# A change to a kernel

A Trainium2 kernel in raw Bass. Each change is traced through the code before it is run; then its result is given, and at the end why.

## The inputs

From the reference program:

~~~python
D_MODEL = 1024
BATCH = 1
SEQ = 256
DEPTH = 1
D_RNN = D_MODEL
N_RNN_BLOCKS = 8
RNN_BLOCK = D_RNN // N_RNN_BLOCKS
RNN_CONV_W = 4
LRU_C = 8.0
D_CONF = D_MODEL
CONF_CONV_W = 31
N_GROUPS = 4
EXPERTS_PER_GROUP = 8
N_EXPERTS = N_GROUPS * EXPERTS_PER_GROUP
TOP_K_IN_GROUP = 2
D_EXPERT = 256
RMS_EPS = 1e-6
LN_EPS = 1e-5
SPLITS = (D_RNN, 2 * D_RNN, 2 * D_RNN + D_CONF, 2 * D_RNN + 2 * D_CONF,
          2 * D_RNN + 2 * D_CONF + D_MODEL)
D_IN_PROJ = 2 * D_RNN + 2 * D_CONF + 2 * D_MODEL
kernel_name = "hawk_conformer_hmoe_block"
_drawn_inputs = setup_inputs
def setup_inputs(seed: int = 0) -> dict:
    key = jax.random.key(seed)
    ks = jax.random.split(key, 24)
    f32 = jnp.float32
    L = DEPTH
    def nrm(k, shape, scale):
        return jax.random.normal(k, shape, f32) * scale
    a0 = jax.random.uniform(ks[6], (L, D_RNN), f32, 0.9, 0.999)
    return {
        "x": jax.random.normal(ks[0], (BATCH, SEQ, D_MODEL), f32),
        "g_mix": 1.0 + nrm(ks[1], (L, D_MODEL), 0.01),
        "w_in": nrm(ks[2], (L, D_MODEL, D_IN_PROJ), D_MODEL ** -0.5),
        "rnn_conv_w": nrm(ks[3], (L, RNN_CONV_W, D_RNN), RNN_CONV_W ** -0.5),
        "rnn_conv_b": nrm(ks[4], (L, D_RNN), 0.01),
        "lru_w_r": nrm(ks[5], (L, N_RNN_BLOCKS, RNN_BLOCK, RNN_BLOCK), RNN_BLOCK ** -0.5),
        "lru_b_r": nrm(ks[7], (L, N_RNN_BLOCKS, RNN_BLOCK), 0.01),
        "lru_w_i": nrm(ks[8], (L, N_RNN_BLOCKS, RNN_BLOCK, RNN_BLOCK), RNN_BLOCK ** -0.5),
        "lru_b_i": nrm(ks[9], (L, N_RNN_BLOCKS, RNN_BLOCK), 0.01),
        "lru_a_param": jnp.log(a0) - jnp.log1p(-a0),
        "w_rnn_out": nrm(ks[10], (L, D_RNN, D_MODEL), D_RNN ** -0.5),
        "conf_conv_w": nrm(ks[11], (L, CONF_CONV_W, D_CONF), CONF_CONV_W ** -0.5),
        "conf_conv_b": nrm(ks[12], (L, D_CONF), 0.01),
        "conf_ln_g": 1.0 + nrm(ks[13], (L, D_CONF), 0.01),
        "conf_ln_b": nrm(ks[14], (L, D_CONF), 0.01),
        "w_conf_out": nrm(ks[15], (L, D_CONF, D_MODEL), D_CONF ** -0.5),
        "w_out": nrm(ks[16], (L, D_MODEL, D_MODEL), D_MODEL ** -0.5),
        "g_ffn": 1.0 + nrm(ks[17], (L, D_MODEL), 0.01),
        "w_group_router": nrm(ks[18], (L, D_MODEL, N_GROUPS), D_MODEL ** -0.5),
        "b_group_router": nrm(ks[19], (L, N_GROUPS), 0.01),
        "w_expert_router": nrm(ks[20], (L, D_MODEL, N_EXPERTS), D_MODEL ** -0.5),
        "b_expert_router": nrm(ks[21], (L, N_EXPERTS), 0.01),
        "w_gate": nrm(ks[22], (L, N_EXPERTS, D_MODEL, D_EXPERT), D_MODEL ** -0.5),
        "w_up": nrm(ks[23], (L, N_EXPERTS, D_MODEL, D_EXPERT), D_MODEL ** -0.5),
        "w_down": nrm(jax.random.fold_in(key, 99), (L, N_EXPERTS, D_EXPERT, D_MODEL), D_EXPERT ** -0.5),
        "g_final": 1.0 + nrm(jax.random.fold_in(key, 100), (D_MODEL,), 0.01),
    }
def setup_inputs(seed=0):
    import zlib
    import numpy as np
    out = dict(_drawn_inputs(seed))
    spreads = {}
    factors = {'g_mix': 12.03,
     'rnn_conv_b': 8.801,
     'lru_b_r': 36.98,
     'lru_b_i': 29.551,
     'conf_ln_g': 200.0,
     'conf_ln_b': 200.0,
     'b_group_router': 21.568,
     'b_expert_router': 64.0,
     'g_final': 181.31,
     'conf_conv_b': 8.0,
     'g_ffn': 8.0}
    for name, (base, spread) in spreads.items():
        noise = np.random.default_rng([zlib.crc32(name.encode()), seed]).standard_normal(out[name].shape)
        drawn = base * np.exp(spread * noise) if base else spread * noise
        out[name] = __import__('jax').numpy.asarray(drawn.astype(out[name].dtype))
    for name, factor in factors.items():
        out[name] = (out[name] * factor).astype(out[name].dtype)
    return out
~~~

## The kernel

This version passes the check below. Parts that the changes do not touch are left out, as marked.

~~~python
from contextlib import ExitStack
import concourse.bass as bass
from concourse import mybir
F32 = mybir.dt.float32
F32R = mybir.dt.float32r
BF16 = mybir.dt.bfloat16
I32 = mybir.dt.int32
ALU = mybir.AluOpType
ACT = mybir.ActivationFunctionType
ENG = mybir.EngineType
AX = mybir.AxisListType.X
P = 128
T = 256
TC = T // P
D = 1024
KC = D // P
CONVW = 31
RNNW = 4
LRU_C = 8.0
RMS_EPS = 1e-6
LN_EPS = 1e-5
# ... lines 22 to 30 left out
PN = PANEL // KC
SEG = D // PN
NMIX = 9 * SEG
UNITS = 6
RING = 8
SPAN = 4
SPAN_UNITS = SPAN * UNITS
EXTRA = 20
# ... lines 39 to 45 stand in the diff
R_GMIX, R_RCB, R_RCW, R_BR, R_BI, R_A, R_CCB, R_LNG, R_LNB, R_GFFN, R_CCW = 0, 1, 2, 6, 7, 8, 9, 10, 11, 12, 13
NROW = R_CCW + CONVW
def bcast(ap, axis, n):
    shape = list(ap.shape)
    shape[axis] = n
    return ap.broadcast_to(shape)
def build(nc, x, g_mix, w_in, rnn_conv_w, rnn_conv_b, lru_w_r, lru_b_r, lru_w_i, lru_b_i, lru_a_param,
          w_rnn_out, conf_conv_w, conf_conv_b, conf_ln_g, conf_ln_b, w_conf_out, w_out, g_ffn,
          w_group_router, b_group_router, w_expert_router, b_expert_router, w_gate, w_up, w_down,
          g_final, out):
    stack = ExitStack()
    mixer_mem = ExitStack()
    def sb(name, shape, dt=F32, where=None):
        return (where or stack).enter_context(nc.sbuf_tensor(name, shape, dt))
    def loop(engine, lo, hi):
        return nc.Fori(lo, hi, engines=(engine,), hint_back_edge=True)
    def sem(name):
        return stack.enter_context(nc.semaphore(name))
    with stack:
        ps = stack.enter_context(nc.psum_tensor("ps", [P, 8, 512], F32))
# ... lines 66 to 68 left out
        with ExitStack() as alias:
            hres = sb("hres", [P, TC, D], F32, alias)
            actT = sb("actT", [P, KC, T], F32, alias)
        extra = sb("extra", [P, 2, PANEL])
        par = sb("par", [P, KC, NROW])
        ident = sb("ident", [P, P])
        ones = sb("ones", [P, P])
        tri_b = sb("tri_b", [P, P], BF16)
# ... lines 77 to 83 stand in the diff
        slot_no = sb("slot_no", [P, 1])
        pair_row = sb("pair_row", [QUAD, 2, P], BF16)
        selT = sb("selT", [P, 2, T], F32R)
        wslot = sb("wslot", [P, 2])
        ssp = sb("ssp", [P, TC, SEG])
        u_hi = sb("u_hi", [P, KC, T], F32R, mixer_mem)
        u_lo = sb("u_lo", [P, KC, T], F32R, mixer_mem)
        MIXER = [("bufG", 0), ("cpad", CONVW - 1), ("bufC", 0), ("bufA", RNNW - 1), ("gateA", 0),
                 ("bufB", 0), ("bufD", 0), ("gateB", 0)]
        with ExitStack() as alias:
            bufG, cpad, bufC, bufA, gateA, bufB, bufD, gateB = (
                sb(name, [P, KC, T + pad], F32, alias) for name, pad in MIXER)
        bufG_r, cpad_r, bufC_r, bufA_r, gateA_r, _, _, _ = (
            sb(name + "_r", [P, KC, T + pad], F32R, mixer_mem) for name, pad in MIXER)
        vecs = bufB[0:NROW, 0:4, :].rearrange("p a b -> p (a b)")
        gmix = bufD[0:1, 0:4, :].rearrange("p a b -> p (a b)")
        u_tok = bufC[:, :, :].rearrange("p (t a) b -> p t (a b)", t=TC)
        lruw = gateB[:, :, :].rearrange("p (w a) (h j) -> p w (a h) j", w=2, h=2)
        lsc = sb("lsc", [P, 8, KC], F32, mixer_mem)
        lnw = sb("lnw", [P, 3, T], F32, mixer_mem)
# ... lines 104 to 106 left out
        with ExitStack() as alias:
            hg = sb("hg", [P, TC, D], F32, alias)
        xslot = sb("xslot", [P, KC, QUAD * SLOTS], F32, moe_mem)
        hn_hi = sb("hn_hi", [P, TC, D], F32R, moe_mem)
        hn_lo = sb("hn_lo", [P, TC, D], F32R, moe_mem)
        sel = sb("sel", [P, TC, QUAD * SLOTS], F32R, moe_mem)
        gffn = sb("gffn", [P, D], F32, moe_mem)
        gfin = sb("gfin", [P, D], F32, moe_mem)
        y_hi = sb("y_hi", [P, D], F32R, moe_mem)
        y_lo = sb("y_lo", [P, D], F32R, moe_mem)
# ... lines 117 to 124 left out
        rank_q = sb("rank_q", [QUAD, NQ, T], BF16, moe_mem)
        rankT = sb("rankT", [NE, T], BF16, moe_mem)
        x_in = [sem(f"x_in{tc}") for tc in range(TC)]
# ... lines 128 to 134 stand in the diff
        pe_h_in = sem("pe_h_in")
        out_done = sem("out_done")
        gp_step = sem("gp_step")
# ... lines 138 to 147 left out
        par_ready = sem("par_ready")
# ... lines 149 to 154 left out
        act_split = sem("act_split")
        dve_split = sem("dve_split")
        act_lexp = sem("act_lexp")
# ... lines 158 to 163 stand in the diff
        dve_conv4 = sem("dve_conv4")
        pe_lru = sem("pe_lru")
        act_lru = sem("act_lru")
        dve_lru = sem("dve_lru")
        dve_cmul = sem("dve_cmul")
        dve_conv = sem("dve_conv")
        dve_tap = sem("dve_tap")
# ... lines 171 to 176 stand in the diff
        dve_yb = sem("dve_yb")
        pe_wout = sem("pe_wout")
        dve_h = sem("dve_h")
# ... lines 180 to 222 left out
            return w.rearrange("(k p) n -> p k n", p=P)
        win_v = rows_by_chunk(w_in[0])
        tail_v = [rows_by_chunk(w[0]) for w in (w_rnn_out, w_conf_out, w_out)]
# ... lines 226 to 231 stand in the diff
            return ps[:, 4 + i % 2, j * T:(j + 1) * T]
        def rnn_acc(i, j):
            return ps[:, 4 + i % 2, j * T:(j + 1) * T]
# ... lines 235 to 242 left out
        param_rows = [(R_GMIX, g_mix), (R_CCW, conf_conv_w[0]), (R_RCW, rnn_conv_w[0]), (R_RCB, rnn_conv_b),
                      (R_CCB, conf_conv_b), (R_GFFN, g_ffn),
                      (R_BR, lru_b_r.rearrange("l h j -> l (h j)")),
                      (R_BI, lru_b_i.rearrange("l h j -> l (h j)")), (R_A, lru_a_param),
# ... lines 247 to 250 left out
        def _(sp):
            for tc in range(TC):
                sp.dma_start(hres[:, tc, :], x_v[:, tc, :]).then_inc(x_in[tc], 16)
            def load_unit(g, n, quarters=range(4)):
                pair, part = n % UNITS // 3, n % 3
                dst, full = (extra[:, :, :], extra_full) if n == EXTRA else (unit(n % RING), ex_full[n % RING])
                for quarter in quarters:
                    j, h = quarter // 2, quarter % 2
                    e = g % NQ * QUAD + (2 * pair + j)
                    if part < 2:
                        src = (w_gate, w_up)[h][0, bass.ds(e, 1), :, :].rearrange("a (p k) n -> p (a k) n", p=P)
                        src = src[:, part * KC // 2:(part + 1) * KC // 2, :]
                        d = dst[:, j, h * D:(h + 1) * D].rearrange("p (k n) -> p k n", n=FE)
                    else:
                        src = w_down[0, bass.ds(e, 1), :, :].rearrange("a (f p) n -> p (a f) n", p=P)[:, h, :]
                        d = dst[:, j, h * D:(h + 1) * D]
                    sp.dma_start(d, src).then_inc(full, 16)
            def place_free(first, n):
# ... lines 269 to 272 left out
                if part < 2:
                    sp.wait_ge((pe_gu_half, pe_gu)[part], g * 2 + (pair + 1))
                else:
                    sp.wait_ge(pe_down, g * 2 + (pair + 2))
            order = [(seg, p) for p in range(SEG) for seg in (SEG_CVAL, SEG_CGATE)]
            order += [(seg, p) for seg in (SEG_RNN, SEG_GELU, SEG_GA, SEG_GB, 6, 7, 8) for p in range(SEG)]
            for k in range(NMIX):
                if k >= SEG:
                    sp.wait_ge(pe_chunk, KC + 2 * (k - SEG + 1))
                seg, p = order[k]
                if seg < 6:
                    src = win_v[:, :, seg * D + p * PN: seg * D + (p + 1) * PN]
# ... lines 285 to 291 stand in the diff
                    for w, v in enumerate((lru_w_r, lru_w_i)):
                        sp.dma_start(lruw[:, w, :, :], v[0].rearrange("h i j -> i h j")).then_inc(lruw_in, 16)
                if k == K_GB:
                    sp.dma_start(wrt[:, :, 0:NG], rows_by_chunk(w_group_router[0])).then_inc(router_in, 16)
                    sp.dma_start(wrt[:, :, NG:], rows_by_chunk(w_expert_router[0])).then_inc(router_in, 16)
                    sp.dma_start(brt[:, 0:NG], bcast(b_group_router, 0, P)).then_inc(router_in, 16)
                    sp.dma_start(brt[:, NG:], bcast(b_expert_router, 0, P)).then_inc(router_in, 16)
                if K_RNN <= k < K_GA:
                    load_unit(0, (k - K_RNN) // 4, ((k - K_RNN) % 4,))
                if K_YB <= k < K_WOUT:
# ... lines 302 to 309 stand in the diff
                for s in (HI_SLOT + p, MIX_SLOT + p):
                    load_unit(0, s // 2)
            sp.wait_ge(pe_h_in, 1)
            load_unit(EXTRA // UNITS, EXTRA)
            sp.wait_ge(dve_rankT, 1)
            for q in range(NQ):
                sp.dma_start(rank_q[:, q, :], rankT[q * QUAD:(q + 1) * QUAD, :]).then_inc(rankq_in, 16)
# ... lines 317 to 320 left out
            sp.wait_ge(rounds_ready, 1)
# ... lines 322 to 326 left out
            for tc in range(TC):
                for half in range(2):
                    cols = slice(half * D // 2, (half + 1) * D // 2)
                    sp.wait_ge(dve_out, 2 * tc + half + 1)
                    sp.dma_start(out_v[:, tc, cols], hres[:, tc, cols]).then_inc(out_done, 16)
            sp.wait_ge(out_done, 16 * 2 * TC)
        @block.gpsimd
        def _(gp):
            n = [0]
            def link(ins):
                n[0] += 1
                ins.then_inc(gp_step, 1)
                gp.wait_ge(gp_step, n[0])
            link(gp.memset(ident[:, :], 0.0))
            link(gp.memset(ones[:, :], 1.0))
            link(gp.affine_select(out=ident[:, :], in_=ident[:, :], compare_op=ALU.not_equal, fill=1.0, base=0,
                                  pattern=[[-1, P]], channel_multiplier=1))
# ... lines 344 to 349 stand in the diff
                         allow_small_or_imprecise_dtypes=True))
            link(gp.iota(desc[:, :], pattern=[[-1, NE]], base=NE, channel_multiplier=0,
                         allow_small_or_imprecise_dtypes=True))
            for half in (slice(0, SLOTS), slice(SLOTS, P)):
                link(gp.iota(slot_no[half, :], pattern=[[0, 1]], base=1, channel_multiplier=1,
                             allow_small_or_imprecise_dtypes=True))
            link(gp.tensor_scalar(selT[:, :, :].rearrange("p a (b t) -> p (a b) t", b=TC),
                                  bcast(ones[:, :].rearrange("p (a t) -> p a t", a=1), 1, 2 * TC),
                                  0.0, None, ALU.mult))
            gp.memset(wslot[:, :], 0.0).then_inc(dve_ws, 1)
            gp.wait_ge(dve_ws, 1)
            link(gp.memset(pair_row[:, :, :], 0.0))
            link(gp.affine_select(out=pair_row[:, :, :].rearrange("q a (b s) -> q (a b) s", b=2),
# ... lines 363 to 365 left out
            for k in POOL_LO:
                gp.wait_ge(act_whi, SPLIT.index(k) + 1)
                for part in range(WLO_PARTS):
                    cols = slice(part * PANEL // WLO_PARTS, (part + 1) * PANEL // WLO_PARTS)
                    gp.tensor_tensor(ring_r[:, MIX_SLOT + k % SEG, cols], ring[:, MIX_SLOT + k % SEG, cols],
                                     ring_r[:, HI_SLOT + k % SEG, cols].bitcast(F32), ALU.subtract
                                     ).then_inc(gp_wlo, 1)
        @block.scalar
        def _(act):
            act.dma_start(gmix, g_mix).then_inc(gmix_in, 16)
            def ready(func, n):
                act.activation(stat[:, 16 + n:17 + n], ones[:, 0:1], func)
            act.wait_ge(gp_step, 2)
            ready(ACT.Sqrt, 0)
            for tc in range(TC):
                act.wait_ge(x_in[tc], 16)
                act.activation(gateA[:, 4 * tc:4 * tc + 4, :].rearrange("p a b -> p (a b)"), hres[:, tc, :], ACT.Square,
                               accum_out=stat[:, tc:tc + 1]).then_inc(act_ssq, 1)
                act.wait_ge(dve_var, tc + 1)
                act.activation(stat[:, 4 + tc:5 + tc], stat[:, 2 + tc:3 + tc], ACT.Sqrt).then_inc(act_std, 1)
            for b in range(2):
                act.wait_ge(pe_uT, b + 1)
                act.activation(uT_pair(actT, b), ps[:, 4 + b, :], ACT.Copy).then_inc(act_uT, 1)
            for b in range(4):
# ... lines 390 to 393 left out
                act.activation(uT_pair(u_hi, b), ps[:, 4 + b, :], ACT.Copy).then_inc(act_evac, 2)
            def take_conformer(k):
                if k % 2 and k > 3:
                    act.wait_ge(dve_cmul, k // 2 * 2 - 2)
                for j in range(2):
                    c = k // 2 * 2 + j
                    act.wait_ge(pe_chunk, KC + 2 * k + j + 1)
                    d = cpad[:, c, CONVW - 1:] if k % 2 == 0 else gate_acc(k // 2, j)
                    act.activation(d, ps[:, (2 * k + j) % 4, 0:T], ACT.Copy if k % 2 == 0 else ACT.Sigmoid
                                   ).then_inc(act_evac, 1)
            def weight_hi(k):
                act.wait_ge(mixw_full[k % SEG], 16 * (k // SEG + 1))
                act.activation(ring_r[:, HI_SLOT + k % SEG, :], ring[:, MIX_SLOT + k % SEG, :], ACT.Copy
                               ).then_inc(act_whi, 1)
# ... lines 408 to 412 left out
            def take_ga(p):
                take_panel(K_GA + p, ACT.Sigmoid, gateA)
            def take_gb(p):
                take_panel(K_GB + p, ACT.Sigmoid, gateB)
            def take_ya(p):
                take_panel(K_YA + p, ACT.Copy, bufD)
            for k in SPLIT[:3]:
                weight_hi(k)
            def first_taps(i):
                act.wait_ge(dve_cmul, i * 2 + 2)
                if i >= 2:
                    act.wait_ge(dve_conv, (i - 1) * 2)
                for c in (2 * i, 2 * i + 1):
                    act.activation(conv_acc(i, c % 2), cpad[:, c, 0:T], ACT.Identity, scale=par[:, c, R_CCW:R_CCW + 1],
                                   bias=par[:, c, R_CCB:R_CCB + 1]).then_inc(act_ctap, 1)
            def take_rnn(i):
                for c in (2 * i, 2 * i + 1):
                    act.wait_ge(pe_chunk, 3 * KC + c + 1)
                    act.activation(bufA[:, c, RNNW - 1:], ps[:, c % 4, 0:T], ACT.Copy).then_inc(act_evac, 1)
            def rnn_first_taps(i):
# ... lines 433 to 437 left out
                for c in (2 * i, 2 * i + 1):
                    act.activation(rnn_acc(i, c % 2), bufA[:, c, 0:T], ACT.Identity, scale=par[:, c, R_RCW:R_RCW + 1],
# ... lines 440 to 448 stand in the diff
                elif k < K_GELU:
# ... lines 450 to 461 stand in the diff
                    first_taps(2)
                if k == K_GELU:
# ... lines 464 to 468 left out
            for m in range(2 * KC):
# ... lines 470 to 472 left out
                act.activation((bufC, bufD)[w][:, c, :], ps[:, m % 4, 0:T], ACT.Sigmoid,
                               bias=par[:, c, row:row + 1]).then_inc(act_lru, 1)
            act.wait_ge(dve_lsc, 1)
            act.wait_ge(act_lru, 2 * KC)
            act.wait_ge(dve_conv4, KC)
            for c in range(KC):
                act.activation(bufA[:, c, 0:T], bufC[:, c, :], ACT.Tanh, scale=lsc[:, 7, c:c + 1]
                               ).then_inc(act_lru, 1)
            weight_hi(K_GA + 3)
            take_ga(0)
            for c in range(KC):
                act.wait_ge(act_lru, 2 * KC + c + 1)
                act.activation(bufC[:, c, :], bufC[:, c, :], ACT.Exp, scale=lsc[:, 7, c:c + 1]
                               ).then_inc(act_lru, 1)
            weight_hi(K_GA + 4)
            take_ga(1)
            act.wait_ge(dve_lru, 1)
            act.wait_ge(act_lru, 4 * KC)
# ... lines 491 to 506 stand in the diff
            take_gb(2)
            weight_hi(K_YA + 2)
# ... lines 509 to 516 stand in the diff
            for c in range(KC):
                act.activation(bufC[:, c, :], cpad[:, c, CONVW - 1:], ACT.Silu, scale=par[:, c, R_LNG:R_LNG + 1],
                               bias=par[:, c, R_LNB:R_LNB + 1]).then_inc(act_silu, 1)
            act.wait_ge(act_silu, KC)
            for half in C_HALVES:
                act.activation(cpad_r[:, half, 0:T], bufC[:, half, :], ACT.Copy).then_inc(act_split, 1)
            weight_hi(K_YB + 1)
            take_ya(2)
            take_ya(3)
            for p in range(SEG):
                weight_hi(K_YB + 2 + p)
                for c in (2 * p, 2 * p + 1):
                    act.wait_ge(dve_yb, 2 * c + 2)
                    act.activation(bufA_r[:, c, 0:T], gateA[:, c, :], ACT.Copy).then_inc(act_split, 1)
            weight_hi(K_WOUT + 2)
            weight_hi(K_WOUT + 3)
# ... lines 533 to 537 left out
            def take_hT(p):
                for c in (2 * p, 2 * p + 1):
                    act.wait_ge(pe_hT, c + 1)
                    act.activation(actT[:, c, :], ps[:, c % 2, 0:T], ACT.Copy).then_inc(act_hT, 1)
            ready(ACT.Sqrt, 1)
            for p in range(SEG):
# ... lines 544 to 547 left out
            act.activation(stat[:, 4:6], stat[:, 2:4], ACT.Sqrt).then_inc(act_std, 1)
            take_hT(SEG - 1)
            act.wait_ge(dve_rstd2, 1)
            act.wait_ge(dve_hg, 2 * SEG)
            for tc in range(TC):
                act.activation(hn_hi[:, tc, :], hg[:, tc, :], ACT.Copy, scale=stat[:, 6 + tc:7 + tc]
                               ).then_inc(act_hn, 1)
            act.wait_ge(dve_route, 1)
            act.activation(rt[:, 1, :, 0:NG], rt[:, 0, :, 0:NG], ACT.Exp).then_inc(act_rexp, 1)
            act.wait_ge(dve_route, 2)
            act.activation(stat[:, 2:4], stat[:, 8:10], ACT.Exp).then_inc(act_rexp, 1)
# ... lines 559 to 561 left out
            def weighted_hi(pair, downs, weights):
                act.wait_ge(pe_down, downs)
                act.wait_ge(dve_ws, weights)
                act.activation(y_hi[:, :], ps[:, 6:8, :].rearrange("p a b -> p (a b)"), ACT.Copy,
                               scale=wslot[:, pair:pair + 1]).then_inc(act_yhi, 1)
            act.wait_ge(dve_rankT, 1)
            with loop(ENG.Activation, 0, n_rounds * NQ) as g:
                for c in range(KC // 2):
# ... lines 570 to 572 left out
                    act.activation(xslot[:, 2 * c:2 * c + 2, :].rearrange("p a b -> p (a b)"), ps[:, 4 + c % 2, :],
                                   ACT.Copy).then_inc(act_xslot, 1)
# ... lines 575 to 584 left out
            for half in range(2):
                act.wait_ge((pe_down_half, pe_down)[half], n_rounds * (2 * NQ) + half)
                act.activation(y_hi[:, half * 512:(half + 1) * 512], ps[:, 6 + half, :], ACT.Copy,
                               scale=wslot[:, 1:2]).then_inc(act_yhi, 1)
            ready(ACT.Sqrt, 2)
            act.wait_ge(pe_scat, n_rounds * (4 * NQ) + 4)
            for tc in range(TC):
                act.activation(xslot[:, 4 * tc:4 * tc + 4, :].rearrange("p a b -> p (a b)"),
                               ps[:, 2 * tc:2 * tc + 2, :].rearrange("p a b -> p (a b)"), ACT.Square,
                               accum_out=stat[:, tc:tc + 1]).then_inc(act_fssq, 1)
                act.wait_ge(dve_fin, 2 * tc + 1)
                act.activation(stat[:, 4 + tc:5 + tc], stat[:, 2 + tc:3 + tc], ACT.Sqrt).then_inc(act_fstd, 1)
        @block.vector
        def _(v):
# ... lines 599 to 603 left out
            def link(ins):
                v.wait_ge(dve_step, step(ins))
            def weight_lo(k):
                v.wait_ge(act_whi, SPLIT.index(k) + 1)
                v.tensor_tensor(ring_r[:, MIX_SLOT + k % SEG, :], ring[:, MIX_SLOT + k % SEG, :],
                                ring_r[:, HI_SLOT + k % SEG, :].bitcast(F32), ALU.subtract).then_inc(dve_wlo, 1)
            def operand_lo(count, lo, full, hi):
                v.wait_ge(act_split, count - 1)
                v.tensor_tensor(lo, full, hi.bitcast(F32), ALU.subtract).then_inc(dve_split, 1)
            for tc in range(TC):
                v.wait_ge(act_ssq, tc + 1)
                v.tensor_scalar(stat[:, 2 + tc:3 + tc], stat[:, tc:tc + 1], 1.0 / D, RMS_EPS, ALU.mult, ALU.add
                                ).then_inc(dve_var, 1)
                v.wait_ge(act_std, tc + 1)
                v.reciprocal(stat[:, 6 + tc:7 + tc], stat[:, 4 + tc:5 + tc]).then_inc(dve_rstd, 1)
            for half in range(2):
                cols = slice(half * D // 2, (half + 1) * D // 2)
                v.wait_ge(pe_gmix, half + 1)
                for tc in range(TC):
                    v.wait_ge(dve_rstd, tc + 1)
                    v.scalar_tensor_tensor(out=u_tok[:, tc, cols], in0=hres[:, tc, cols],
                                           scalar=stat[:, 6 + tc:7 + tc], in1=ps[:, half, :],
# ... lines 626 to 629 left out
            for b in range(4):
                v.wait_ge(act_evac, 2 * b + 2)
                v.tensor_tensor(uT_pair(u_lo, b), ps[:, 4 + b, :], uT_pair(u_hi, b).bitcast(F32), ALU.subtract
# ... lines 633 to 658 stand in the diff
                    v.tensor_tensor(cpad[:, c, CONVW - 1:], cpad[:, c, CONVW - 1:], gate_acc(i, c % 2), ALU.mult
                                    ).then_inc(dve_cmul, 1)
            def conformer_conv(i, between):
                v.wait_ge(act_ctap, i * 2 + 2)
                for k in range(1, CONVW):
                    if k in between:
                        between[k]()
                    for j in range(2):
                        c = 2 * i + j
                        if k > 1:
                            v.wait_ge(dve_tap, i * 2 * (CONVW - 2) + 2 * (k - 2) + j + 1)
                        v.scalar_tensor_tensor(out=cpad[:, c, CONVW - 1:] if k == CONVW - 1 else conv_acc(i, j),
                                               in0=cpad[:, c, k:k + T], scalar=par[:, c, R_CCW + k:R_CCW + k + 1],
                                               in1=conv_acc(i, j), op0=ALU.mult, op1=ALU.add
                                               ).then_inc(dve_conv if k == CONVW - 1 else dve_tap, 1)
            def rnn_conv(i):
                v.wait_ge(act_tap, i * 2 + 2)
                for k in range(1, RNNW):
                    for j in range(2):
# ... lines 678 to 680 left out
                        v.scalar_tensor_tensor(out=bufB[:, c, :] if k == RNNW - 1 else rnn_acc(i, j),
                                               in0=bufA[:, c, k:k + T], scalar=par[:, c, R_RCW + k:R_RCW + k + 1],
                                               in1=rnn_acc(i, j), op0=ALU.mult, op1=ALU.add
                                               ).then_inc(dve_conv4 if k == RNNW - 1 else dve_rtap, 1)
            def input_gate():
# ... lines 686 to 724 stand in the diff
            for p in range(SEG):
                for c in (2 * p, 2 * p + 1):
                    v.wait_ge(pe_chunk, KC + 7 * KC + c + 1)
                    v.tensor_tensor(gateB[:, c, :], gateB[:, c, :], ps[:, c % 4, 0:T], ALU.mult).then_inc(dve_yb, 1)
                    v.wait_ge(dve_yb, 2 * c + 1)
                    v.tensor_tensor(gateA[:, c, :], gateA[:, c, :], gateB[:, c, :], ALU.add).then_inc(dve_yb, 1)
                for c in (2 * p, 2 * p + 1):
                    operand_lo(5 + c, gateA_r[:, c, :], gateA[:, c, :], bufA_r[:, c, 0:T])
                weight_lo(K_YB + 2 + p)
            for p in range(SEG):
                for tc in range(TC):
                    v.wait_ge(pe_wout, 2 * p + tc + 1)
# ... lines 737 to 743 stand in the diff
                        v.tensor_scalar(wrt[:, c, :], wrt[:, c, :], par[:, c, R_GFFN:R_GFFN + 1], None, ALU.mult
                                        ).then_inc(dve_gw, 1)
                for tc in range(TC):
                    v.wait_ge(dve_h, 2 * p + tc + 1)
                    cols = slice(p * PN, (p + 1) * PN)
                    v.tensor_tensor(by_stride(hg[:, tc, :])[:, cols.start // KC:cols.stop // KC, :],
                                    hres[:, tc, cols].rearrange("p (a k) -> p a k", k=KC),
                                    gffn[:, cols].rearrange("p (a k) -> p a k", k=KC), ALU.mult).then_inc(dve_hg, 1)
            v.wait_ge(act_ssq, TC + 2 * SEG)
            link(v.tensor_reduce(stat[:, 0:2], ssp[:, :, :], AX, ALU.add))
            v.tensor_scalar(stat[:, 2:4], stat[:, 0:2], 1.0 / D, RMS_EPS, ALU.mult, ALU.add).then_inc(dve_var, 1)
            v.wait_ge(act_std, TC + 1)
            v.reciprocal(stat[:, 6:8], stat[:, 4:6]).then_inc(dve_rstd2, 1)
            v.wait_ge(dve_rstd2, 1)
            def hn_low(tc, half):
                cols = slice(half * D // 2, (half + 1) * D // 2)
                v.wait_ge(act_hn, tc + 1)
                v.scalar_tensor_tensor(out=hn_lo[:, tc, cols], in0=hg[:, tc, cols], scalar=stat[:, 6 + tc:7 + tc],
                                       in1=hn_hi[:, tc, cols].bitcast(F32), op0=ALU.mult, op1=ALU.subtract
                                       ).then_inc(dve_hn, 1)
            def col(k):
                return stat[:, k:k + TC].rearrange("p (t a) -> p t a", a=1)
            v.wait_ge(pe_logit, 1)
            for tc in range(TC):
                last = step(v.scalar_tensor_tensor(out=logit[:, tc, :], in0=ps[:, 2 + tc, 0:NG + NE],
                                                   scalar=stat[:, 6 + tc:7 + tc], in1=brt[:, :],
                                                   op0=ALU.mult, op1=ALU.add))
# ... lines 771 to 773 left out
            def first_of(dst, src, top, width, tmp):
                link(v.tensor_tensor(rt[:, tmp, :, 0:width], src, bcast(top, 2, width), ALU.is_equal))
                d = bcast(desc[:, 0:width].rearrange("p (a w) -> p a w", a=1), 1, TC)
                link(v.tensor_tensor(rt[:, tmp, :, 0:width], rt[:, tmp, :, 0:width], d, ALU.mult))
                link(v.tensor_reduce(stat[:, 14:16], rt[:, tmp, :, 0:width], AX, ALU.max))
                link(v.tensor_tensor(dst, rt[:, tmp, :, 0:width], bcast(col(14), 2, width), ALU.is_equal))
            link(v.tensor_reduce(stat[:, 12:14], gl, AX, ALU.max))
            v.tensor_tensor(rt[:, 0, :, 0:NG], gl, bcast(col(12), 2, NG), ALU.subtract).then_inc(dve_route, 1)
            first_of(rt[:, 2, :, 0:NG], gl, col(12), NG, 3)
            link(v.tensor_scalar(rt[:, 3, :, 0:NG], rt[:, 2, :, 0:NG], -1.0, 1e30, ALU.add, ALU.mult))
            e4 = rt[:, 4, :, :].rearrange("p t (g e) -> p (t g) e", g=NG)
            for tc in range(TC):
                drop = bcast(rt[:, 3, tc, 0:NG].rearrange("p (g a) -> p g a", a=1), 2, PER_GROUP)
# ... lines 787 to 795 left out
            v.tensor_tensor(stat[:, 8:10], stat[:, 10:12], stat[:, 12:14], ALU.subtract).then_inc(dve_route, 1)
            first_of(rt[:, 8, :, :], rt[:, 7, :, :], col(10), NE, 6)
            v.tensor_tensor(mask[:, :, :], rt[:, 5, :, :], rt[:, 8, :, :], ALU.add).then_inc(dve_mask, 1)
# ... lines 799 to 820 left out
            v.tensor_copy(rounds[:, :], stat[:, 13:14]).then_inc(rounds_ready, 1)
# ... lines 822 to 835 left out
            link(v.tensor_tensor(rt[:, 8, :, :], rt[:, 8, :, :], bcast(col(14), 2, NE), ALU.mult))
            link(v.tensor_tensor(rt[:, 10, :, :], rt[:, 5, :, :], rt[:, 8, :, :], ALU.add))
# ... lines 838 to 850 left out
            with loop(ENG.DVE, 0, n_rounds) as r:
                with loop(ENG.DVE, 0, NQ) as q:
                    g = r * NQ + q
                    weighted_lo(1, g * 2 + 1)
                    for pair in range(2):
                        v.wait_ge(pe_ws, g * 2 + (pair + 1))
                        for j in range(2):
                            half = slice(SLOTS * j, SLOTS * (j + 1))
                            v.tensor_reduce(wslot[half, pair:pair + 1], ps[half, 6, 2 * j:2 * j + 2], AX, ALU.add
# ... lines 860 to 871 left out
                v.tensor_scalar(rank[:, :, :], rank[:, :, :], -float(SLOTS), None, ALU.add).then_inc(dve_step, 1)
                v.wait_ge(dve_selT, (r + 1) * NQ)
                v.tensor_scalar(slot_no[:, :], slot_no[:, :], float(SLOTS), None, ALU.add).then_inc(dve_step, 1)
                v.wait_ge(dve_step, r * 2 + (own + 2))
            v.wait_ge(dve_ws, n_rounds * (4 * NQ) + 1)
            for half in range(2):
                cols = slice(half * 512, (half + 1) * 512)
                v.wait_ge(act_yhi, n_rounds * (2 * NQ) + (half + 1))
# ... lines 880 to 885 stand in the diff
                                ).then_inc(dve_fin, 1)
                v.wait_ge(act_fstd, tc + 1)
                v.reciprocal(stat[:, 6 + tc:7 + tc], stat[:, 4 + tc:5 + tc]).then_inc(dve_fin, 1)
                v.wait_ge(dve_fin, 2 * tc + 2)
                for half in range(2):
                    cols = slice(half * 512, (half + 1) * 512)
                    v.scalar_tensor_tensor(out=hres[:, tc, cols], in0=ps[:, 2 * tc + half, :],
                                           scalar=stat[:, 6 + tc:7 + tc], in1=gfin[:, cols],
                                           op0=ALU.mult, op1=ALU.mult).then_inc(dve_out, 1)
        @block.tensor
        def _(pe):
            def keep_warm(n, bank=5):
                for _ in range(n):
                    pe.matmul(ps[:, bank, 0:P], ones[:, :], ones[:, :], start=True, stop=True)
            pe.wait_ge(gp_step, 3)
            keep_warm(7, bank=3)
            pe.wait_ge(gmix_in, 16)
# ... lines 903 to 909 stand in the diff
                    for c in C_CHUNKS[half]:
                        last = pe.transpose(ps[:, 4 + c // 2, c % 2 * T + tc * P:c % 2 * T + (tc + 1) * P],
# ... lines 912 to 914 left out
            keep_warm(1, bank=3)
            def parameter_columns():
                pe.wait_ge(vec_in, 16 * len(param_parts))
                pe.wait_ge(dve_split, 4)
                for c in range(KC):
                    last = pe.transpose(ps[:, 7, c * NROW:(c + 1) * NROW], vecs[:, c * P:(c + 1) * P],
                                        ident[0:NROW, 0:NROW])
# ... lines 922 to 942 left out
            def wait_low(k):
                if k in POOL_LO:
                    pe.wait_ge(gp_wlo, WLO_PARTS * (POOL_LO.index(k) + 1))
                else:
                    pe.wait_ge(dve_wlo, DVE_LO.index(k) + 1)
            def split_panel(k, x_hi, x_lo, before):
                wait_low(k)
                w_hi, w_lo = slot_kn(ring_r, HI_SLOT + k % SEG), slot_kn(ring_r, MIX_SLOT + k % SEG)
# ... lines 951 to 955 left out
            def evac_bank(m):
                pe.wait_ge(act_evac, KC + max(m - 3, 0))
            whole_panel(0, 0, first=True)
            parameter_columns()
            for k in range(1, K_GA):
                split_panel(k, u_hi, u_lo, evac_bank)
            pe.wait_ge(lruw_in, 32)
            for m in range(2 * KC):
# ... lines 964 to 966 left out
                if m < 4:
                    evac_bank(2 * K_GA + m)
                else:
                    pe.wait_ge(act_lru, m - 3)
                pe.matmul(ps[:, m % 4, 0:T], lruw[:, w, c, :], bufB[:, c, :], start=True, stop=True
                          ).then_inc(pe_lru, 1)
            def ga_bank(m):
                if m < 2 * K_GA + 4:
# ... lines 975 to 989 stand in the diff
                if k == K_YA:
                    pe.wait_ge(act_sq, 1)
                    channel_sums(bufB, 5)
            pe.wait_ge(dve_split, 4 + 3)
            def yb_bank(m):
                m -= 2 * K_YB
# ... lines 996 to 999 left out
            for k in range(K_YB, K_WOUT):
# ... lines 1001 to 1017 left out
            for p in range(SEG):
                wait_low(K_WOUT + p)
                w_hi, w_lo = slot_kn(ring_r, HI_SLOT + p), slot_kn(ring_r, MIX_SLOT + p)
                for tc in range(TC):
# ... lines 1022 to 1024 left out
                    split_products(ps[:, 4 + tc, 0:PN], lambda k: bufA_r[:, k, tok], lambda k: gateA_r[:, k, tok],
# ... lines 1026 to 1031 left out
                    pe.wait_ge(dve_gw, KC)
                if p >= 2:
                    logits(p - 2)
# ... lines 1035 to 1041 stand in the diff
            last.then_inc(pe_down, 1)
            for b in range(4):
                if b == 0:
# ... lines 1045 to 1050 left out
            keep_warm(5)
# ... lines 1052 to 1062 left out
            keep_warm(8)
# ... lines 1064 to 1174 left out
~~~

## The check

Each version is built for the chip and then run in the instruction-level simulator with its race detector on. The run must end, and the outputs must be finite and agree with the reference within bounds. A version can fail by a data race, a semaphore race, a deadlock, NaN or inf, wrong values, a read of memory that it has not written, or a refusal by the build. The simulator fills memory that was never written with NaN and refuses most reads of bytes that still belong to an earlier tile.

## Change 1, to the kernel above

~~~diff
--- before.py
+++ after.py
@@ -39,7 +39,7 @@
 LOW = 6
 K_RNN, K_GELU, K_GA, K_GB, K_YA, K_YB, K_WOUT = (n * SEG for n in range(2, 9))
 SPLIT = list(range(1, NMIX))
-POOL_LO = list(range(2, K_YB)) + [K_WOUT + 2, K_WOUT + 3]
+POOL_LO = list(range(2, K_YB + 1)) + [K_WOUT + 2, K_WOUT + 3]
 DVE_LO = [k for k in SPLIT if k not in POOL_LO]
 HI_SLOT, MIX_SLOT = SEG, 2 * SEG
 WLO_PARTS = 2
@@ -77,7 +77,7 @@
         ones_b = sb("ones_b", [P, P], BF16)
         wrt = sb("wrt", [P, KC, NG + NE])
         brt = sb("brt", [P, NG + NE])
-        stat = sb("stat", [P, 20])
+        stat = sb("stat", [P, 21])
         rounds = sb("rounds", [P, 1], I32)
         iota_s = sb("iota_s", [P, SLOTS])
         desc = sb("desc", [P, NE])
@@ -128,7 +128,8 @@
         vec_in = sem("vec_in")
         lruw_in = sem("lruw_in")
         router_in = sem("router_in")
-        gains_in = sem("gains_in")
+        gffn_in = sem("gffn_in")
+        gfin_in = sem("gfin_in")
         mixw_full = [sem(f"mixw_full{i}") for i in range(SEG)]
         ex_full = [sem(f"ex_full{i}") for i in range(RING)]
         extra_full = sem("extra_full")
@@ -158,6 +159,7 @@
         act_tap = sem("act_tap")
         act_ctap = sem("act_ctap")
         dve_labs = sem("dve_labs")
+        dve_ratio = sem("dve_ratio")
         dve_lsc = sem("dve_lsc")
         pe_chunk = sem("pe_chunk")
         act_evac = sem("act_evac")
@@ -171,6 +173,7 @@
         dve_rtap = sem("dve_rtap")
         pe_sum = sem("pe_sum")
         dve_cent = sem("dve_cent")
+        act_mean = sem("act_mean")
         act_sq = sem("act_sq")
         dve_norm = sem("dve_norm")
         act_silu = sem("act_silu")
@@ -226,6 +229,9 @@
         SEG_RNN, SEG_GELU, SEG_CVAL, SEG_CGATE, SEG_GA, SEG_GB = range(6)
         C_CHUNKS = (range(KC // 2), range(KC // 2, KC))
         C_HALVES = (slice(0, KC // 2), slice(KC // 2, KC))
+        par_ps = ps[:, 7, 0:KC * NROW]
+        lru_ps = ps[:, 7, KC * NROW:KC * NROW + 8 * KC].rearrange("p (a k) -> p a k", k=KC)
+        state = ps[:, 4:8, :].rearrange("p a b -> p (a b)")
         def conv_acc(i, j):
             return ps[:, 6 + i % 2, j * T:(j + 1) * T]
         def gate_acc(i, j):
@@ -285,7 +291,7 @@
                 else:
                     src = tail_v[seg - 6][:, :, p * PN:(p + 1) * PN]
                 sp.dma_start(slot_kn(ring, MIX_SLOT + k % SEG), src).then_inc(mixw_full[k % SEG], 16)
-                if k == 1:
+                if k == SEG - 1:
                     for r, v in param_parts:
                         sp.dma_start(vecs[r:r + v.shape[0], :], v).then_inc(vec_in, 16)
                 if k == 5:
@@ -302,8 +308,8 @@
                     load_unit(LOW // UNITS, LOW, (k - K_YB,))
             sp.wait_ge(pe_chunk, KC + 8 * KC)
             sp.wait_ge(dve_yb, 1)
-            sp.dma_start(gffn[:, :], bcast(g_ffn, 0, P)).then_inc(gains_in, 16)
-            sp.dma_start(gfin[:, :], bcast(g_final.rearrange("(a d) -> a d", a=1), 0, P)).then_inc(gains_in, 16)
+            sp.dma_start(gffn[:, :], bcast(g_ffn, 0, P)).then_inc(gffn_in, 16)
+            sp.dma_start(gfin[:, :], bcast(g_final.rearrange("(a d) -> a d", a=1), 0, P)).then_inc(gfin_in, 16)
             load_unit((LOW + 1) // UNITS, LOW + 1)
             for p in (1, 3):
                 sp.wait_ge(pe_wout, 2 * (p + 1))
@@ -344,6 +350,7 @@
             link(gp.memset(ones_b[:, :], 1.0))
             link(gp.affine_select(out=tri_b[:, :], in_=ones_b[:, :], compare_op=ALU.is_gt, fill=0.0, base=0,
                                   pattern=[[1, P]], channel_multiplier=-1))
+            link(gp.memset(stat[:, 20:21], LN_EPS))
             link(gp.memset(bufA[:, :, 0:RNNW - 1], 0.0))
             link(gp.memset(cpad[:, :, 0:CONVW - 1], 0.0))
             link(gp.iota(iota_s[:, :], pattern=[[1, SLOTS]], base=1, channel_multiplier=0,
@@ -440,9 +447,9 @@
                                    bias=par[:, c, R_RCB:R_RCB + 1]).then_inc(act_tap, 1)
             def lru_exp():
                 act.wait_ge(dve_labs, 1)
-                act.activation(lsc[:, 1, :], lsc[:, 0, :], ACT.Exp, scale=-1.0).then_inc(act_lexp, 1)
+                act.activation(lru_ps[:, 1, :], lsc[:, 0, :], ACT.Exp, scale=-1.0).then_inc(act_lexp, 1)
                 ready(ACT.Sigmoid, 3)
-            act.wait_ge(gp_step, 7)
+            act.wait_ge(gp_step, 8)
             for k in range(K_GA):
                 if k < K_RNN:
                     take_conformer(k)
@@ -450,12 +457,12 @@
                     take_rnn(k - K_RNN)
                 else:
                     take_panel(k, ACT.Gelu_apprx_tanh, bufG)
+                if k == 0:
+                    lru_exp()
                 if k == 1:
                     first_taps(0)
                 if k >= 1:
                     weight_hi(k + 3)
-                if k == 4:
-                    lru_exp()
                 if k == 5:
                     first_taps(1)
                 if k == K_RNN + 1:
@@ -491,16 +498,18 @@
             act.activation(bufB[:, :, :], bufC[:, :, :], ACT.Square).then_inc(act_lru, 1)
             weight_hi(K_GA + 5)
             take_ga(2)
+            weight_hi(K_GA + 6)
             act.wait_ge(dve_lru, 2)
             act.activation(bufA[:, :, 0:T], bufB[:, :, :], ACT.Sqrt, scale=-1.0).then_inc(act_lru, 1)
-            weight_hi(K_GA + 6)
             take_ga(3)
             weight_hi(K_GA + 7)
             take_gb(0)
             weight_hi(K_YA)
             take_gb(1)
+            act.wait_ge(pe_sum, 1)
+            act.activation(lnw[:, 0, :], ps[:, 0, 0:T], ACT.Copy, scale=1.0 / D).then_inc(act_mean, 1)
             act.wait_ge(dve_lru, 4)
-            act.activation(bufA_r[:, :, 0:T], bufG[:, :, :], ACT.Copy).then_inc(act_split, 1)
+            act.activation(bufA_r[:, :, 0:T], state.rearrange("p (a b) -> p a b", b=T), ACT.Copy).then_inc(act_split, 1)
             act.wait_ge(dve_cent, 1)
             act.activation(bufB[:, :, :], cpad[:, :, CONVW - 1:], ACT.Square).then_inc(act_sq, 1)
             weight_hi(K_YA + 1)
@@ -509,8 +518,8 @@
             take_gb(3)
             weight_hi(K_YA + 3)
             take_ya(0)
-            act.wait_ge(dve_cent, 2)
-            act.activation(lnw[:, 2, :], lnw[:, 1, :], ACT.Sqrt).then_inc(act_sq, 1)
+            act.wait_ge(pe_sum, 2)
+            act.activation(lnw[:, 2, :], ps[:, 5, 0:T], ACT.Sqrt, scale=1.0 / D, bias=stat[:, 20:21]).then_inc(act_sq, 1)
             weight_hi(K_YB)
             take_ya(1)
             act.wait_ge(dve_norm, 1)
@@ -633,26 +642,30 @@
                                 ).then_inc(dve_split, 1)
             weight_lo(SPLIT[0])
             v.wait_ge(pe_par, 1)
-            v.tensor_copy(par[:, :, :].rearrange("p k r -> p (k r)"), ps[:, 7, 0:KC * NROW]).then_inc(par_ready, 1)
+            v.tensor_copy(par[:, :, :].rearrange("p k r -> p (k r)"), par_ps).then_inc(par_ready, 1)
             v.wait_ge(par_ready, 1)
             a_par = par[:, :, R_A:R_A + 1].rearrange("p k r -> p (k r)")
-            link(v.tensor_scalar(lsc[:, 2, :], a_par, -1.0, None, ALU.mult))
-            v.tensor_tensor(lsc[:, 0, :], lsc[:, 2, :], a_par, ALU.max).then_inc(dve_labs, 1)
-            def lru_scale():
-                v.wait_ge(act_lexp, 1)
-                link(v.tensor_scalar(lsc[:, 2, :], lsc[:, 1, :], 2.0, None, ALU.add))
-                link(v.reciprocal(lsc[:, 3, :], lsc[:, 2, :]))
-                link(v.tensor_tensor(lsc[:, 4, :], lsc[:, 1, :], lsc[:, 3, :], ALU.mult))
-                link(v.tensor_tensor(lsc[:, 5, :], lsc[:, 4, :], lsc[:, 4, :], ALU.mult))
-                link(v.tensor_scalar(lsc[:, 6, :], lsc[:, 5, :], 1.0 / 19, None, ALU.mult))
-                for odd in (17, 15, 13, 11, 9, 7, 5, 3):
-                    link(v.scalar_tensor_tensor(out=lsc[:, 6, :], in0=lsc[:, 6, :], scalar=1.0 / odd,
-                                                in1=lsc[:, 5, :], op0=ALU.add, op1=ALU.mult))
-                link(v.scalar_tensor_tensor(out=lsc[:, 6, :], in0=lsc[:, 6, :], scalar=1.0,
+            a_ps = par_ps.rearrange("p (k r) -> p k r", r=NROW)[:, :, R_A:R_A + 1].rearrange("p k r -> p (k r)")
+            link(v.tensor_scalar(lru_ps[:, 0, :], a_ps, -1.0, None, ALU.mult))
+            link(v.tensor_scalar(lsc[:, 1, :], a_ps, 0.0, LRU_C, ALU.min, ALU.mult))
+            v.tensor_tensor(lsc[:, 0, :], lru_ps[:, 0, :], a_par, ALU.max).then_inc(dve_labs, 1)
+            v.wait_ge(act_lexp, 1)
+            link(v.tensor_scalar(lru_ps[:, 2, :], lru_ps[:, 1, :], 2.0, None, ALU.add))
+            link(v.reciprocal(lsc[:, 2, :], lru_ps[:, 2, :]))
+            v.tensor_tensor(lsc[:, 3, :], lru_ps[:, 1, :], lsc[:, 2, :], ALU.mult).then_inc(dve_ratio, 1)
+            v.tensor_tensor(lru_ps[:, 3, :], lru_ps[:, 1, :], lsc[:, 2, :], ALU.mult).then_inc(dve_ratio, 1)
+            v.wait_ge(dve_ratio, 2)
+            v.tensor_tensor(lsc[:, 4, :], lru_ps[:, 3, :], lsc[:, 3, :], ALU.mult).then_inc(dve_ratio, 1)
+            link(v.scalar_tensor_tensor(out=lru_ps[:, 4, :], in0=lru_ps[:, 3, :], scalar=1.0 / 19,
+                                        in1=lsc[:, 3, :], op0=ALU.mult, op1=ALU.mult))
+            v.wait_ge(dve_ratio, 3)
+            for odd in (17, 15, 13, 11, 9, 7, 5, 3):
+                link(v.scalar_tensor_tensor(out=lru_ps[:, 4, :], in0=lru_ps[:, 4, :], scalar=1.0 / odd,
                                             in1=lsc[:, 4, :], op0=ALU.add, op1=ALU.mult))
-                link(v.tensor_scalar(lsc[:, 3, :], a_par, 0.0, LRU_C, ALU.min, ALU.mult))
-                v.scalar_tensor_tensor(out=lsc[:, 7, :], in0=lsc[:, 6, :], scalar=-2.0 * LRU_C,
-                                       in1=lsc[:, 3, :], op0=ALU.mult, op1=ALU.add).then_inc(dve_lsc, 1)
+            link(v.scalar_tensor_tensor(out=lru_ps[:, 4, :], in0=lru_ps[:, 4, :], scalar=1.0,
+                                        in1=lsc[:, 3, :], op0=ALU.add, op1=ALU.mult))
+            v.scalar_tensor_tensor(out=lsc[:, 7, :], in0=lru_ps[:, 4, :], scalar=-2.0 * LRU_C,
+                                   in1=lsc[:, 1, :], op0=ALU.mult, op1=ALU.add).then_inc(dve_lsc, 1)
             def gated(i):
                 v.wait_ge(act_evac, i * 4 + (KC + 4))
                 for c in (2 * i, 2 * i + 1):
@@ -686,39 +699,36 @@
                 v.wait_ge(act_lru, 2 * KC)
                 v.wait_ge(dve_conv4, KC)
                 v.tensor_tensor(bufD[:, :, :], bufD[:, :, :], bufB[:, :, :], ALU.mult).then_inc(dve_lru, 1)
-            def flat(t):
-                return t[:, :, :].rearrange("p a b -> p (a b)")
+            def chunks(t):
+                return t.rearrange("p (a b) -> p a b", b=T)
             def decay_gate():
                 v.wait_ge(act_lru, 4 * KC + 1)
                 link(v.memset(bufC[:, :, 0:1], 0.0))
                 v.scalar_tensor_tensor(out=bufB[:, :, :], in0=bufB[:, :, :], scalar=1.0, in1=bufA[:, :, 0:T],
                                        op0=ALU.add, op1=ALU.mult).then_inc(dve_lru, 1)
-            v.wait_ge(gp_step, 14)
+            v.wait_ge(gp_step, 15)
             gated(0)
             conformer_conv(0, {20: lambda: gated(1)})
-            conformer_conv(1, {2: lru_scale, 8: lambda: gated(2), 16: lambda: gated(3)})
+            conformer_conv(1, {8: lambda: gated(2), 16: lambda: gated(3)})
             conformer_conv(2, {3: lambda: rnn_conv(0), 7: lambda: rnn_conv(1), 12: lambda: rnn_conv(2),
                                18: lambda: rnn_conv(3)})
-            conformer_conv(3, {9: input_gate, 26: decay_gate})
+            conformer_conv(3, {9: input_gate, 22: decay_gate})
             v.wait_ge(act_lru, 4 * KC + 2)
-            v.tensor_tensor(bufD[:, :, :], bufD[:, :, :], bufA[:, :, 0:T], ALU.mult).then_inc(dve_lru, 1)
+            v.wait_ge(dve_conv, KC)
+            v.tensor_tensor(chunks(state), bufD[:, :, :], bufA[:, :, 0:T], ALU.mult).then_inc(dve_lru, 1)
             v.wait_ge(dve_lru, 3)
-            link(v.tensor_tensor_scan(flat(bufB), flat(bufC), flat(bufD), 0.0, ALU.mult, ALU.add))
+            link(v.tensor_tensor_scan(state, bufC[:, :, :].rearrange("p a b -> p (a b)"), state, 0.0, ALU.mult, ALU.add))
             v.wait_ge(act_evac, 5 * KC)
-            v.tensor_tensor(bufG[:, :, :], bufG[:, :, :], bufB[:, :, :], ALU.mult).then_inc(dve_lru, 1)
+            v.tensor_tensor(chunks(state), bufG[:, :, :], chunks(state), ALU.mult).then_inc(dve_lru, 1)
             centred = cpad[:, :, CONVW - 1:]
-            v.wait_ge(pe_sum, 1)
-            link(v.tensor_scalar(lnw[:, 0, :], ps[:, 4, 0:T], 1.0 / D, None, ALU.mult))
+            v.wait_ge(act_mean, 1)
             v.tensor_tensor(centred, centred, bcast(lnw[:, 0:1, :], 1, KC), ALU.subtract).then_inc(dve_cent, 1)
-            operand_lo(2, bufG_r[:, :, :], bufG[:, :, :], bufA_r[:, :, 0:T])
-            v.wait_ge(pe_sum, 2)
-            v.tensor_scalar(lnw[:, 1, :], ps[:, 5, 0:T], 1.0 / D, LN_EPS, ALU.mult, ALU.add).then_inc(dve_cent, 1)
+            operand_lo(2, bufG_r[:, :, :], chunks(state), bufA_r[:, :, 0:T])
             v.wait_ge(act_sq, 2)
             link(v.reciprocal(lnw[:, 0, :], lnw[:, 2, :]))
             v.tensor_tensor(centred, centred, bcast(lnw[:, 0:1, :], 1, KC), ALU.mult).then_inc(dve_norm, 1)
             for h, half in enumerate(C_HALVES):
                 operand_lo(3 + h, bufC_r[:, half, :], bufC[:, half, :], cpad_r[:, half, 0:T])
-            weight_lo(K_GA + 12)
             weight_lo(K_GA + 13)
             v.wait_ge(act_evac, 8 * KC)
             link(v.tensor_tensor(gateA[:, :, :], gateA[:, :, :], bufD[:, :, :], ALU.mult))
@@ -737,7 +747,7 @@
                     hcol = hres[:, tc, p * PN:(p + 1) * PN]
                     v.tensor_tensor(hcol, hcol, ps[:, 4 + tc, 0:PN], ALU.add).then_inc(dve_h, 1)
                 if p == 0:
-                    v.wait_ge(gains_in, 32)
+                    v.wait_ge(gffn_in, 16)
                 if p == 1:
                     v.wait_ge(router_in, 64)
                     for c in range(KC):
@@ -880,6 +890,7 @@
                 v.scalar_tensor_tensor(out=y_lo[:, cols], in0=ps[:, 6 + half, :], scalar=wslot[:, 1:2],
                                        in1=y_hi[:, cols].bitcast(F32), op0=ALU.mult, op1=ALU.subtract
                                        ).then_inc(dve_ylo, 1)
+            v.wait_ge(gfin_in, 16)
             for tc in range(TC):
                 v.wait_ge(act_fssq, tc + 1)
                 v.tensor_scalar(stat[:, 2 + tc:3 + tc], stat[:, tc:tc + 1], 1.0 / D, RMS_EPS, ALU.mult, ALU.add
@@ -903,7 +914,6 @@
             for b in range(2):
                 pe.matmul(ps[:, b, :], ones[0:1, :], gmix[:, b * 512:(b + 1) * 512], start=True, stop=True
                           ).then_inc(pe_gmix, 1)
-            keep_warm(5, bank=3)
             for half in range(2):
                 for tc in range(TC):
                     pe.wait_ge(dve_utok, half * TC + tc + 1)
@@ -975,15 +985,18 @@
                     pe.wait_ge(act_lru, 2 * KC - 3 + m - 2 * K_GA)
                 else:
                     evac_bank(m)
+                if m == 2 * (K_GB + 2):
+                    pe.wait_ge(act_mean, 1)
             def channel_sums(src, bank):
                 for c in range(KC):
                     last = pe.matmul(ps[:, bank, 0:T], ones[:, :], src[:, c, :], start=(c == 0), stop=(c == KC - 1))
                 last.then_inc(pe_sum, 1)
             for k in range(K_GA, K_YA):
                 split_panel(k, u_hi, u_lo, ga_bank)
-                if k == K_GB:
+                if k == K_GB + 1:
+                    evac_bank(2 * k + 2)
                     pe.wait_ge(dve_conv, KC)
-                    channel_sums(cpad[:, :, CONVW - 1:], 4)
+                    channel_sums(cpad[:, :, CONVW - 1:], 0)
             pe.wait_ge(dve_split, 4 + 1)
             for k in range(K_YA, K_YB):
                 split_panel(k, bufA_r, bufG_r, evac_bank)
@@ -1035,7 +1048,7 @@
             h_transposes(SEG - 1)
             logits(SEG - 2)
             logits(SEG - 1).then_inc(pe_logit, 1)
-            pe.wait_ge(gp_step, 14)
+            pe.wait_ge(gp_step, 15)
             for b in (6, 7):
                 last = pe.matmul(ps[:, b, :], selT[:, 0, 0:P], selT[:, :, :].rearrange("p a t -> p (a t)"),
                                  start=True, stop=True, skip_group_check=True)
~~~

### Trace

1. Diff in order.
   - `POOL_LO` gains panel K_YB, and `weight_lo(K_GA + 12)` goes.
   - `stat` grows to 21 columns. A Pool memset fills column 20, so `gp_step` counts shift.
   - `gains_in` splits into `gffn_in` and `gfin_in`.
   - New semaphores are `dve_ratio` and `act_mean`.
   - New PSUM views are `par_ps` and `lru_ps` (bank 7) and `state` (banks 4 to 7).
   - The parameter DMA moves to k == SEG - 1.
   - `lru_exp` moves to k == 0, and the LRU chain runs early and partly in PSUM.
   - `weight_hi(K_GA + 6)` moves above a wait.
   - The mean moves to ACT from bank 0, and ACT's Sqrt reads bank 5 directly.
   - `decay_gate` moves from tap 26 to 22.
   - Product, scan and gelu product go to `state`.
   - PE drops `keep_warm(5, bank=3)` and moves the first `channel_sums` to K_GB + 1, bank 0.

2. Split panels. K_GA + 12 = K_YB gives SEG = 4, so K_GA=16, K_GB=20, K_YA=24, K_YB=28, K_WOUT=32. `DVE_LO` becomes 1, 29, 30, 31, 32, 33. DVE calls `weight_lo` for SPLIT[0]=1, K_GA+13=29, then 30 to 33, so the lists match. Pool takes 28 after 27, waiting for `act_whi` 28. PE uses `POOL_LO.index`. Closed.

3. `gp_step`. Links: ident 1, ones 2, ident select 3, ones_b 4, tri_b 5, stat 6, bufA 7, cpad 8, iota 9, desc 10, slot_no 11 and 12, selT 13, pair_row 14, its select 15. ACT's wait of 8 covers bufA, cpad and `stat[:, 20]`, and the old 7 covered the same pads. The waits of 15 cover the last link. `ready` writes columns 16 to 19 only.

4. Gains. DVE waits `gffn_in` 16 before the first `hg` product and `gfin_in` 16 before the final loop. Each semaphore has one DMA. The parameter DMA at k=3 has no SP wait before it, because waits start at k=4, and `parameter_columns` still waits for `vec_in`. Closed.

5. Bank 7 layout. NROW = 13+31 = 44, so `par_ps` is columns 0 to 351 and `lru_ps` is 352 to 415, inside 512. Does another engine touch bank 7 then? The u transposes end before `dve_split` 4, which PE waits for. Panels use banks 0 to 3. `first_taps(0)` uses bank 6 and the gates banks 4 and 5. `first_taps(1)` writes bank 7 after `dve_cmul` 4, which comes from `gated(1)`, after the whole chain on the strict FIFO of DVE. ACT's Exp waits for `dve_labs`, and DVE then waits for `act_lexp`. No collision.

6. PSUM inputs. The Trainium skill's PSUM page says a VectorE instruction given two PSUM tensor inputs reads the second as zeros. Pairs: `lru_ps 0` with `a_par`; `lru_ps 1` with `lsc 2` (twice); `lru_ps 3` with `lsc 3` (twice); `lru_ps 4` with `lsc 4`, then `lsc 3`, then `lsc 1`. Later: scan takes bufC and `state`; the gelu product takes bufG and `state`; `operand_lo` takes `state` and bufA_r. Every one has a single PSUM input. The duplicate ratio write exists for this.

7. Chain ordering and value. Ratio writes make `dve_ratio` 1 and 2, then wait 2. `lsc 4` makes 3. `lru_ps 4` is linked, then wait 3. Value: r²/19, then eight steps of (+1/odd)·r², then (+1)·r, then times -16 plus 8·min(a,0) from `lsc 1`. The old formula is the same. ACT no longer writes `lsc 1`.

8. Early chain deadlock? DVE waits `act_lexp`. ACT's `lru_exp` follows `take_conformer(0)`, which needs only `whole_panel(0)`. That precedes `parameter_columns`. `gated(0)` then needs `act_evac` KC+4, from ACT at k=0 and 1, before `first_taps(0)` waits `dve_cmul` 2. No cycle.

9. Weight move. `weight_hi(22)` needs load 22, hence panel 18 finished. Panel 18 (chunks 36, 37) was already taken by `take_ga(2)`. It cannot block on `dve_lru` 2. The `act_whi` order stays ascending.

10. Mean in bank 0. After panel 21 (chunks 42, 43, banks 2, 3), `evac_bank(44)` waits `act_evac` KC+41, so chunk 40, last in bank 0, is out. The sum waits `dve_conv` 8. ACT takes panel 21, waits `pe_sum` 1, copies bank 0 and raises `act_mean`. Before chunk 44, `ga_bank` waits at m == 44 = 2·22. Can conv(3) stall? `decay_gate` at tap 22 waits `act_lru` 33, from ACT's Square, which needs only `input_gate` at tap 9. ACT's Sqrt then waits `dve_lru` 2 and reaches `take_gb(1)` without `pe_sum`. PE needs evacuations 38 and 39 for panel 21, from `take_ga(3)`. No cycle.

11. `state` in banks 4 to 7. It is written after `dve_conv` KC and `act_lru` 34. Convolution and gate accumulators are consumed by then; `input_gate` waited `dve_conv4` KC. The scan reads and writes the same elements in step, after `dve_lru` 3, and its link precedes the gelu product. ACT reads `state` after `dve_lru` 4, while DVE works on cpad or waits. `operand_lo(2)` waits `act_split` 1, so the two reads do not overlap. The open question is PE's sum into bank 5: `pe.wait_ge(dve_split, 4 + 1)` stands before panel 24, so DVE's read of `state` is finished. Closed.

12. SBUF reuse. bufG_r is written only after the gelu product read bufG. bufB is squared over after `dve_cent` 1, behind the Sqrt that read it. bufD is refilled by `take_ya(0)`, behind `dve_lru` 4. `lnw 0` is rewritten only after `act_sq` 2, which follows the subtraction.

13. Variance. ACT waits `pe_sum` 2 after `take_ya(0)`. PE's sum needs `act_sq` 1, issued before. Scale 1/D plus LN_EPS from `stat[:, 20]` equals the removed line. PE's later bank 5 writes follow `dve_split` 7, behind `act_sq` 2. The second sum in bank 5 is the last user before that.

14. Hidden lines could hold another `dve_step` constant or a further bank user; nothing printed shows one. The riskiest new access is `state` over banks 4 to 7, closed by `dve_conv` KC before and `dve_split` 5 after. The forecast is a pass.

Verdict before the run: it passes the check (chance of passing: 88 in 100).

### Result

The version passed the check. It also gave the right result on a Trainium2 chip.

## Why change 1 passed

A near version failed with a data race:

~~~text
RaceCondition: Single-core race (core 0)
WRITE(ps) without proper synchronization with prior op READ(ps) which is DVE instruction #309, but this WRITE is only synchronized with DVE instructions through #308.
[cut]
~~~

From that version to this one:

~~~diff
--- before.py
+++ after.py
@@ -715,4 +715,5 @@
             conformer_conv(3, {9: input_gate, 22: decay_gate})
             v.wait_ge(act_lru, 4 * KC + 2)
+            v.wait_ge(dve_conv, KC)
             v.tensor_tensor(chunks(state), bufD[:, :, :], bufA[:, :, 0:T], ALU.mult).then_inc(dve_lru, 1)
             v.wait_ge(dve_lru, 3)
~~~

The weak spot is the first write to `state`. That view covers banks 4 to 7 of `ps`, and `conv_acc(3, j)` is bank 7, columns 0 to 511. In `conformer_conv(3, ...)` the last tap, k = 30, reads each accumulator and writes `cpad`. The product `v.tensor_tensor(chunks(state), ...)` follows on the same engine. `v.wait_ge(act_lru, 4 * KC + 2)` depends on DVE work only up to `decay_gate` at tap 22. The tap-30 instructions wait on `dve_tap` up to 3*58 + 2*28 + 2 = 232, which is the end of tap 29, so nothing before the product covers tap 30.

`v.wait_ge(dve_conv, KC)` does. Each of four convolutions adds 2, so 8 means every last tap has completed. The near version lacks only this line. Its message names a write of `ps` after DVE read #309, ordered only through #308: likely the product against a tap-30 read, with #308 the last tap-29 instruction.

The message gives the rule: queue order on DVE does not order a write after an earlier read. The Trainium skill's VectorE page warns only of same-engine read-after-write. The near version on a chip is not run. Before the change the product went to `bufD`, in SBUF, so it could not touch the accumulators.

The trace in hindsight. The forecast was right. Step 11 decided it: it names `dve_conv` KC and `act_lru` 34 as the waits before `state` is written, though it does not work out that tap 30 is what the first one covers. The recounts hold: panel K_YB = 28, `gp_step` 15, `lru_ps` columns 352 to 415, `evac_bank(44)` waiting KC+41, and one PSUM tensor input per listed instruction. Step 11's "reads and writes the same elements in step" was a guess about the in-place scan; the result settles it for this scan. Steps 3, 5, 8 and 13 lean partly on left-out lines (the last Pool links, other bank users, `whole_panel`, PE's later bank 5 writes), as step 14 admits in general.

To carry over. When a DVE result is moved from SBUF into PSUM banks that held accumulators, find the last instruction that reads them, on DVE itself too, and check that a semaphore wait covers its completion before the first new write.
